# Clearing of the MoE running sum and the y_added counting that guards it on the vector, scalar and tensor engines

A Trainium2 kernel in raw Bass, reviewed for correctness before it was run.

## The reference

~~~python
import jax, jax.numpy as jnp
from jax import lax
import numpy as np
D_MODEL = 1024
BATCH = 1
SEQ = 256
DEPTH = 2
GRID_W = 64
NA_HEADS = 16
NA_HEAD_DIM = D_MODEL // NA_HEADS
WIN_H = 8
WIN_W = 16
GQA_Q_HEADS = 16
GQA_KV_HEADS = 4
GQA_HEAD_DIM = D_MODEL // GQA_Q_HEADS
ROPE_THETA = 10000.0
Q_BLOCK = 128
D_FF = D_MODEL * 7 // 2
N_EXPERTS = 8
TOP_K = 2
EPS = 1e-6
N_EVEN = (DEPTH + 1) // 2
N_ODD = DEPTH // 2
kernel_name = "hybrid_natten_axial_gqa_moe_encoder"
def rmsnorm(x, g):
    xf = x.astype(jnp.float32)
    y = xf * lax.rsqrt(jnp.mean(xf * xf, axis=-1, keepdims=True) + EPS)
    return (y * g.astype(jnp.float32)).astype(x.dtype)
def rope_1d(x, pos):
    half = x.shape[-1] // 2
    freqs = ROPE_THETA ** (-jnp.arange(half, dtype=jnp.float32) / half)
    ang = pos.astype(jnp.float32)[:, None] * freqs[None, :]
    cos = jnp.cos(ang)[:, None, :]
    sin = jnp.sin(ang)[:, None, :]
    xf = x.astype(jnp.float32)
    x1, x2 = xf[..., :half], xf[..., half:]
    out = jnp.concatenate([x1 * cos - x2 * sin, x2 * cos + x1 * sin], axis=-1)
    return out.astype(x.dtype)
def axial_rope(x, row_pos, col_pos):
    half = x.shape[-1] // 2
    return jnp.concatenate([rope_1d(x[..., :half], row_pos),
                            rope_1d(x[..., half:], col_pos)], axis=-1)
def swiglu(h, w_gate, w_up, w_down):
    return (jax.nn.silu(h @ w_gate) * (h @ w_up)) @ w_down
def neighborhood_attention(h, w_qkv, rpb, w_o):
    B, S, D = h.shape
    rows = S // GRID_W
    kh = min(WIN_H, rows)
    qkv = (h @ w_qkv).reshape(B, rows, GRID_W, 3, NA_HEADS, NA_HEAD_DIM)
    q = qkv[..., 0, :, :] * (NA_HEAD_DIM ** -0.5)
    k = qkv[..., 1, :, :]
    v = qkv[..., 2, :, :]
    cols = jnp.arange(GRID_W)
    col_start = jnp.clip(cols - WIN_W // 2, 0, GRID_W - WIN_W)
    col_idx = col_start[:, None] + jnp.arange(WIN_W)[None, :]
    col_off = col_idx - cols[:, None] + (WIN_W - 1)
    def row_step(args):
        q_r, r = args
        rs = jnp.clip(r - kh // 2, 0, rows - kh)
        k_band = lax.dynamic_slice_in_dim(k, rs, kh, axis=1)
        v_band = lax.dynamic_slice_in_dim(v, rs, kh, axis=1)
        k_nb = k_band[:, :, col_idx]
        v_nb = v_band[:, :, col_idx]
        row_off = rs + jnp.arange(kh) - r + (WIN_H - 1)
        bias = rpb[:, row_off[None, :, None], col_off[:, None, :]]
        s = jnp.einsum('bqhd,biqjhd->bhqij', q_r, k_nb).astype(jnp.float32)
        s = s + bias.astype(jnp.float32)[None]
        p = jax.nn.softmax(s.reshape(B, NA_HEADS, GRID_W, kh * WIN_W), axis=-1)
        p = p.reshape(B, NA_HEADS, GRID_W, kh, WIN_W).astype(v.dtype)
        return jnp.einsum('bhqij,biqjhd->bqhd', p, v_nb)
    o = lax.map(row_step, (q.transpose(1, 0, 2, 3, 4), jnp.arange(rows)))
    o = o.transpose(1, 0, 2, 3, 4).reshape(B, S, NA_HEADS * NA_HEAD_DIM)
    return o @ w_o
def axial_gqa(h, w_qkv, q_g, k_g, w_o):
    B, S, D = h.shape
    nq = GQA_Q_HEADS * GQA_HEAD_DIM
    nkv = GQA_KV_HEADS * GQA_HEAD_DIM
    groups = GQA_Q_HEADS // GQA_KV_HEADS
    qkv = h @ w_qkv
    q = qkv[..., :nq].reshape(B, S, GQA_Q_HEADS, GQA_HEAD_DIM)
    k = qkv[..., nq:nq + nkv].reshape(B, S, GQA_KV_HEADS, GQA_HEAD_DIM)
    v = qkv[..., nq + nkv:].reshape(B, S, GQA_KV_HEADS, GQA_HEAD_DIM)
    q = rmsnorm(q, q_g)
    k = rmsnorm(k, k_g)
    t = jnp.arange(S)
    row_pos = t // GRID_W
    col_pos = t % GRID_W
    q = axial_rope(q, row_pos, col_pos) * (GQA_HEAD_DIM ** -0.5)
    k = axial_rope(k, row_pos, col_pos)
    nb = S // Q_BLOCK
    qb = q.reshape(B, nb, Q_BLOCK, GQA_KV_HEADS, groups, GQA_HEAD_DIM).transpose(1, 0, 2, 3, 4, 5)
    def block(q_blk):
        s = jnp.einsum('bqkgd,bskd->bkgqs', q_blk, k).astype(jnp.float32)
        p = jax.nn.softmax(s, axis=-1).astype(v.dtype)
        return jnp.einsum('bkgqs,bskd->bqkgd', p, v)
    o = lax.map(block, qb)
    o = o.transpose(1, 0, 2, 3, 4, 5).reshape(B, S, nq)
    return o @ w_o
def moe_swiglu(h, w_router, w_gate, w_up, w_down):
    B, S, D = h.shape
    ht = h.reshape(B * S, D)
    logits = (ht @ w_router).astype(jnp.float32)
    top_vals, top_idx = lax.top_k(logits, TOP_K)
    gates = jax.nn.softmax(top_vals, axis=-1)
    gate_full = jnp.sum(jax.nn.one_hot(top_idx, N_EXPERTS, dtype=jnp.float32) * gates[..., None], axis=1)
    y = jnp.zeros((B * S, D), jnp.float32)
    for e in range(N_EXPERTS):
        y = y + gate_full[:, e:e + 1] * swiglu(ht, w_gate[e], w_up[e], w_down[e]).astype(jnp.float32)
    return y.astype(h.dtype).reshape(B, S, D)
def setup_inputs(seed: int = 0) -> dict:
    key = jax.random.key(seed)
    ks = jax.random.split(key, 16)
    f32 = jnp.float32
    D = D_MODEL
    nq = GQA_Q_HEADS * GQA_HEAD_DIM
    nkv = GQA_KV_HEADS * GQA_HEAD_DIM
    def w(k, shape, fan_in):
        return jax.random.normal(k, shape, f32) * (fan_in ** -0.5)
    return {
        "x": jax.random.normal(ks[0], (BATCH, SEQ, D), f32),
        "norm_g": 1.0 + 0.05 * jax.random.normal(ks[1], (DEPTH, 4, D), f32),
        "na_w_qkv": w(ks[2], (N_EVEN, D, 3 * NA_HEADS * NA_HEAD_DIM), D),
        "na_rpb": 0.02 * jax.random.normal(ks[3], (N_EVEN, NA_HEADS, 2 * WIN_H - 1, 2 * WIN_W - 1), f32),
        "na_w_o": w(ks[4], (N_EVEN, NA_HEADS * NA_HEAD_DIM, D), NA_HEADS * NA_HEAD_DIM),
        "gqa_w_qkv": w(ks[5], (N_ODD, D, nq + 2 * nkv), D),
        "gqa_q_norm": 1.0 + 0.05 * jax.random.normal(ks[6], (N_ODD, GQA_HEAD_DIM), f32),
        "gqa_k_norm": 1.0 + 0.05 * jax.random.normal(ks[7], (N_ODD, GQA_HEAD_DIM), f32),
        "gqa_w_o": w(ks[8], (N_ODD, nq, D), nq),
        "ffn_w_gate": w(ks[9], (N_EVEN, D, D_FF), D),
        "ffn_w_up": w(ks[10], (N_EVEN, D, D_FF), D),
        "ffn_w_down": w(ks[11], (N_EVEN, D_FF, D), D_FF),
        "moe_w_router": w(ks[12], (N_ODD, D, N_EXPERTS), D),
        "moe_w_gate": w(ks[13], (N_ODD, N_EXPERTS, D, D_FF), D),
        "moe_w_up": w(ks[14], (N_ODD, N_EXPERTS, D, D_FF), D),
        "moe_w_down": w(ks[15], (N_ODD, N_EXPERTS, D_FF, D), D_FF),
    }
def reference(x, norm_g, na_w_qkv, na_rpb, na_w_o, gqa_w_qkv, gqa_q_norm, gqa_k_norm, gqa_w_o,
              ffn_w_gate, ffn_w_up, ffn_w_down, moe_w_router, moe_w_gate, moe_w_up, moe_w_down):
    h = x
    for i in range(DEPTH):
        j = i // 2
        a = rmsnorm(h, norm_g[i, 0])
        if i % 2 == 0:
            a = neighborhood_attention(a, na_w_qkv[j], na_rpb[j], na_w_o[j])
        else:
            a = axial_gqa(a, gqa_w_qkv[j], gqa_q_norm[j], gqa_k_norm[j], gqa_w_o[j])
        h = h + rmsnorm(a, norm_g[i, 1])
        f = rmsnorm(h, norm_g[i, 2])
        if i % 2 == 0:
            f = swiglu(f, ffn_w_gate[j], ffn_w_up[j], ffn_w_down[j])
        else:
            f = moe_swiglu(f, moe_w_router[j], moe_w_gate[j], moe_w_up[j], moe_w_down[j])
        h = h + rmsnorm(f, norm_g[i, 3])
    return h
_drawn_inputs = setup_inputs
def setup_inputs(seed=0):
    import zlib
    import numpy as np
    out = dict(_drawn_inputs(seed))
    spreads = {}
    factors = {}
    for name, (base, spread) in spreads.items():
        noise = np.random.default_rng([zlib.crc32(name.encode()), seed]).standard_normal(out[name].shape)
        drawn = base * np.exp(spread * noise) if base else spread * noise
        out[name] = __import__('jax').numpy.asarray(drawn.astype(out[name].dtype))
    for name, factor in factors.items():
        out[name] = (out[name] * factor).astype(out[name].dtype)
    return out
~~~

## The kernel before

This version passed the check below.

Parts that the change does not touch are left out, as marked.

~~~python
from contextlib import ExitStack
import numpy as np
import concourse.bass as bass
from concourse import mybir
F32 = mybir.dt.float32
F32R = mybir.dt.float32r
I32 = mybir.dt.int32
ACT = mybir.ActivationFunctionType
ALU = mybir.AluOpType
AX = mybir.AxisListType
P = 128
D = 1024
SEQ = 256
T = SEQ // P
KC = D // P
GRID_W = 64
ROWS = SEQ // GRID_W
HEADS = 16
HD = 64
KV_HEADS = 4
WIN_H, WIN_W = 8, 16
RPB_H, RPB_W = 2 * WIN_H - 1, 2 * WIN_W - 1
D_FF = D * 7 // 2
E = 8
TOP_K = 2
EPS = 1e-6
NQ = HEADS * HD
NKV = KV_HEADS * HD
QKV1 = NQ + 2 * NKV
NORM_HEADS = HEADS + KV_HEADS
MASKED = -1e30
COLS = 512
PK = 4
RAW = 6
SPLIT = 3
STEPS = D_FF // COLS
FFN_PIECES = 6 * STEPS
# ... lines 38 to 43 left out
MAX_OVER = TOP_K * SEQ // (P + 1)
JOB_COLS = E + MAX_OVER + 1
C_IDENT, C_IOTA, C_BEFORE, C_ONES = 0, P, 2 * P, 3 * P
C_TRI = 4 * P
C_EXP = C_TRI + E * E
C_COS = C_EXP + E
C_SIN = C_COS + T * HD
C_ALL = C_SIN + T * HD
# ... lines 52 to 73 left out
def encoder_kernel(nc, x, norm_g, na_w_qkv, na_rpb, na_w_o, gqa_w_qkv, gqa_q_norm, gqa_k_norm, gqa_w_o,
# ... lines 75 to 77 left out
    with ctx:
        def sb(name, shape, dt=F32, scope=None):
            return (scope or ctx).enter_context(nc.sbuf_tensor(name, shape, dt))
        def sem(name):
            return ctx.enter_context(nc.semaphore(name))
# ... lines 83 to 85 left out
        h = sb("h", [P, T, D])
        nrm = sb("nrm", [P, T, D])
        act_hi = sb("act_hi", [P, KC, SEQ], F32R)
        act_lo = sb("act_lo", [P, KC, SEQ], F32R)
# ... lines 90 to 118 left out
        attn.close()
        ffn = ExitStack()
        hid = sb("hid", [P, T, COLS], F32, ffn)
        sil = sb("sil", [P, T, COLS], F32, ffn)
        hT_hi = sb("hT_hi", [P, 2, T, PK * P], F32R, ffn)
        hT_lo = sb("hT_lo", [P, 2, T, PK * P], F32R, ffn)
        tok_hi = sb("tok_hi", [P, T, D], F32R, ffn)
        tok_lo = sb("tok_lo", [P, T, D], F32R, ffn)
        y_sb = sb("y_sb", [P, D], F32, ffn)
        fT = sb("fT", [P, KC, SEQ], F32, ffn)
        pick = sb("pick", [P, T, P], F32R, ffn)
        pick_g = sb("pick_g", [P, T, P], F32, ffn)
        pick_gT = sb("pick_gT", [P, T, P], F32, ffn)
        wr = sb("wr", [P, KC, E], F32, ffn)
        logit = sb("logit", [P, T, E], F32, ffn)
        pair = sb("pair", [P, T, E, E], F32, ffn)
        pair2 = sb("pair2", [P, T, E, E], F32, ffn)
        chosen = sb("chosen", [P, T, E], F32, ffn)
        gate = sb("gate", [P, T, E], F32, ffn)
        pos = sb("pos", [P, T, E], F32, ffn)
        r8 = sb("r8", [P, 6, E], F32, ffn)
        r1 = sb("r1", [P, 16], F32, ffn)
        prod8 = sb("prod8", [P, T, E], F32, ffn)
        job_pos = sb("job_pos", [P, T, JOB_COLS], F32, ffn)
        job_gate = sb("job_gate", [P, T, JOB_COLS], F32, ffn)
        cur = sb("cur", [P, 2, T], F32, ffn)
        over_f = sb("over_f", [P, 1 + MAX_OVER], F32, ffn)
        over = sb("over", [P, 1 + MAX_OVER], I32, ffn)
        ffn.close()
        ps = ctx.enter_context(nc.psum_tensor("ps", [P, 8, COLS], F32))
        landed = [sem(f"piece_landed_{i}") for i in range(RAW)]
        hi_ready, lo_ready, piece_used = sem("hi_ready"), sem("lo_ready"), sem("piece_used")
        x_in, cst_in, gain_in = sem("x_in"), sem("cst_in"), [sem("gain_in_0"), sem("gain_in_1")]
        bias_in, bias_masked, qk_gain_in, wr_in = sem("bias_in"), sem("bias_masked"), sem("qk_gain_in"), sem("wr_in")
        gain_used = sem("gain_used")
        sumsq_ready, meansq_ready, std_ready = sem("sumsq_ready"), sem("meansq_ready"), sem("std_ready")
        nrm_ready, nrm_turned, act_hi_ready, act_ready = (
            sem("nrm_ready"), sem("nrm_turned"), sem("act_hi_ready"), sem("act_ready"))
        h_ready = sem("h_ready")
        dve_chain = sem("dve_chain")
        qkv_ready, qkv_kept = [sem("qkv0_ready"), sem("qkv1_ready")], [sem("qkv0_kept"), sem("qkv1_kept")]
        att = [{n: sem(f"{n}_{i}") for n in (
            "scores_ready", "biased", "max_ready", "exp_ready", "probs_ready", "probs_turned", "pT_ready",
            "o_ready", "o_hi_ready", "o_split")} for i in range(2)]
        proj_ready = sem("proj_ready")
        heads_ms, heads_std, heads_ready, heads_turned, heads_kept = (
            sem("heads_ms"), sem("heads_std"), sem("heads_ready"), sem("heads_turned"), sem("heads_kept"))
        f0 = {n: sem(f"ffn_{n}") for n in ("gu", "silu", "hid", "turned", "hT_hi", "hT", "y")}
        fj = {n: sem(f"job_{n}") for n in ("gu", "silu", "hid", "turned", "hT_hi", "hT", "y")}
        tok_hi_ready, tok_ready, fT_ready, logits_ready = (
            sem("tok_hi_ready"), sem("tok_ready"), sem("fT_ready"), sem("logits_ready"))
        logits_kept, logits_exp, chosen_ready, pos_ready, over_ready = (
            sem("logits_kept"), sem("logits_exp"), sem("chosen_ready"), sem("pos_ready"), sem("over_ready"))
        cur_ready, pick_ready, gathered, x_hi_ready, x_ready = (
            sem("cur_ready"), sem("pick_ready"), sem("gathered"), sem("x_hi_ready"), sem("x_ready"))
        pick_turned, pickT_ready, y_kept, scattered, y_added = (
            sem("pick_turned"), sem("pickT_ready"), sem("y_kept"), sem("scattered"), sem("y_added"))
        sum_cleared, out_stored = sem("sum_cleared"), sem("out_stored")
        def rows_of(ap):
            return ap.rearrange("p b (r c) -> p b r c", c=GRID_W)[:, :, :, ::-1]
        def outputs(layer, u, acts):
            a, t = u // 2, u % 2
            dst = acts[:, 2 * a:2 * a + 2, t * P:(t + 1) * P]
            src = ps[:, 6 + u % 2, 0:2 * P].rearrange("p (b n) -> p b n", b=2)
            if layer == 0:
                return dst.rearrange("p b (r c) -> p b r c", c=GRID_W), rows_of(src)
            return dst, src
        def w_piece(w, k0, c0):
            return w[k0:k0 + PK * P, c0:c0 + COLS].rearrange("(b p) n -> p b n", p=P)
        def columns_then_halves(w, width):
            return [(w, half * PK * P, c0) for c0 in range(0, width, COLS) for half in range(2)]
        def swiglu_pieces(w_gate, w_up, w_down):
            pieces = []
            for s in range(STEPS + 1):
                if s < STEPS:
                    for w in (w_gate, w_up):
                        pieces += [(w, half * PK * P, s * COLS) for half in range(2)]
                if s >= 1:
                    pieces += [(w_down, (s - 1) * COLS, half * COLS) for half in range(2)]
            return pieces
        front = (columns_then_halves(na_w_qkv[0], 3 * D) + columns_then_halves(na_w_o[0], D)
                 + swiglu_pieces(ffn_w_gate[0], ffn_w_up[0], ffn_w_down[0])
                 + columns_then_halves(gqa_w_qkv[0], QKV1) + columns_then_halves(gqa_w_o[0], D))
        assert len(front) == J0 and FFN_PIECES % RAW == 0 and FFN_PIECES % SPLIT == 0
        block = ctx.enter_context(nc.Block())
        @block.sync
        def _(sp):
            def load(n, src, job=0):
                if not isinstance(n, int) or n >= RAW or not isinstance(job, int):
                    sp.wait_ge(lo_ready, job * FFN_PIECES + n - RAW + 1)
                sp.dma_start(raw[:, n % RAW, :, :], src).then_inc(landed[n % RAW], 16)
            def load_expert(job, expert):
                pieces = swiglu_pieces(moe_w_gate[0, expert], moe_w_up[0, expert], moe_w_down[0, expert])
                for i, piece in enumerate(pieces):
                    load(J0 + i, w_piece(*piece), job)
            sp.dma_start(h[:], x[0].rearrange("(t p) d -> p t d", p=P)).then_inc(x_in, 16)
            for n, piece in enumerate(front):
                load(n, w_piece(*piece))
            with sp.Fori(0, E) as e:
                load_expert(e, e)
            sp.wait_ge(over_ready, 1)
            n_over = sp.value_load(over[0:1, 0:1], min_val=0, max_val=MAX_OVER)
            with sp.If(n_over > 0):
                with sp.Fori(0, n_over) as i:
                    e = sp.value_load(over[0:1, bass.ds(i + 1, 1)], min_val=0, max_val=E - 1)
                    load_expert(i + E, e)
            for t in range(T):
                sp.wait_ge(h_ready, 4 * T - T + t + 1)
                sp.dma_start(out[0, t * P:(t + 1) * P, :], h[:, t, :]).then_inc(out_stored, 16)
            sp.wait_ge(out_stored, 16 * T)
        @block.gpsimd
        def _(pool):
            def load_gain(k):
                if k >= 2:
                    pool.wait_ge(gain_used, k - 1)
# ... lines 234 to 265 left out
        def _(act):
# ... lines 267 to 278 left out
            def sum_squares(k, t, src):
                act.activation(nrm[:, t, :], src, ACT.Square, accum_out=sumsq[:, t:t + 1]).then_inc(sumsq_ready, 1)
            def pre_norm(k, turned, bank):
                for t in range(T):
# ... lines 283 to 370 left out
            for t in range(T):
                act.wait_ge(heads_ms, t + 1)
                act.activation(head_std[:], head_ms[:], ACT.Sqrt).then_inc(heads_std, 1)
                act.wait_ge(heads_turned, t + 1)
                act.activation(qT[:, :, t * P:(t + 1) * P],
                               ps[:, 0:2, :].rearrange("p b (c n) -> p (b c) n", c=4), ACT.Copy).then_inc(heads_kept, 1)
                act.activation(kT[:, 0:KV_HEADS, t * P:(t + 1) * P],
                               ps[:, 2, :].rearrange("p (c n) -> p c n", c=4), ACT.Copy).then_inc(heads_kept, 1)
            split_until(O1 + SPLIT)
            attention(1)
            split_until(J0)
            act.wait_ge(proj_ready, 2)
            post_norm(5, 0)
            split_until(J0 + SPLIT)
            pre_norm(6, 12, 4)
            for t in range(T):
                act.wait_ge(nrm_ready, T * 3 + t + 1)
                act.activation(tok_hi[:, t, :], nrm[:, t, :], ACT.Copy).then_inc(tok_hi_ready, 1)
            for b in range(2 * T):
                t, c = b // 2, b % 2
                act.wait_ge(nrm_turned, 12 + b + 1)
                act.activation(fT[:, 4 * c:4 * c + 4, t * P:(t + 1) * P],
                               ps[:, 4 + b, :].rearrange("p (c n) -> p c n", c=4), ACT.Copy).then_inc(fT_ready, 1)
            act.wait_ge(logits_kept, 1)
            for t in range(T):
                act.activation(gate[:, t, :], logit[:, t, :], ACT.Exp, bias=r1[:, t:t + 1]).then_inc(logits_exp, 1)
            def keep_gathered(j):
                act.wait_ge(gathered, j + 1)
                act.activation(act_hi[:, :, 0:P], ps[:, 6:8, :].rearrange("p b (c n) -> p (b c) n", c=4), ACT.Copy
                               ).then_inc(x_hi_ready, 1)
            def expert_job(j):
                split_at[0] = max(J0, J0 + SPLIT if isinstance(j, int) else J0)
                split_until(J0 + SPLIT, j)
                act.wait_ge(pick_turned, j + 1)
                if not isinstance(j, int):
                    act.wait_ge(scattered, j)
                act.activation(pick_gT[:], ps[:, 1, 0:T * P].rearrange("p (t n) -> p t n", t=T), ACT.Copy
                               ).then_inc(pickT_ready, 1)
                for s in range(STEPS):
                    split_until(J0 + 6 * s + (4 if s else 6), j)
                    act.wait_ge(fj["gu"], j * STEPS + s + 1)
                    act.activation(sil[:, 0, :], ps[:, 2 * (s % 2), :], ACT.Silu).then_inc(fj["silu"], 1)
                    split_until(J0 + min(6 * s + 8, FFN_PIECES), j)
                    act.wait_ge(fj["turned"], j * STEPS + s + 1)
                    act.activation(hT_hi[:, 0, 0, :], ps[:, 2 * (s % 2), :], ACT.Copy).then_inc(fj["hT_hi"], 1)
                keep_gathered(j + 1)
                act.wait_ge(fj["y"], j + 1)
                act.activation(y_sb[:], ps[:, 4:6, :].rearrange("p b n -> p (b n)"), ACT.Copy).then_inc(y_kept, 1)
            keep_gathered(0)
            expert_job(0)
            with act.Fori(1, E) as j:
                expert_job(j)
            act.wait_ge(over_ready, 1)
            n_over = act.value_load(over[0:1, 0:1], min_val=0, max_val=MAX_OVER)
            with act.If(n_over > 0):
                with act.Fori(0, n_over) as i:
                    expert_job(i + E)
            act.wait_ge(y_added, (n_over + E) * T)
            for t in range(T):
                act.activation(fT[:, 4 * t:4 * t + 4, :].rearrange("p c n -> p (c n)"), nrm[:, t, :], ACT.Square,
                               accum_out=sumsq[:, t:t + 1]).then_inc(sumsq_ready, 1)
            for t in range(T):
                root(7, t)
        @block.vector
        def _(dve):
            split_at = [0]
            links = [0]
            def link(ins):
                links[0] += 1
                ins.then_inc(dve_chain, 1)
                dve.wait_ge(dve_chain, links[0])
            def split_until(end, job=None):
                for n in range(split_at[0], end):
                    base = 0 if job is None else job
                    dve.wait_ge(hi_ready, base * FFN_PIECES + n + 1)
                    dve.tensor_tensor(w_lo[:, n % SPLIT], raw[:, n % RAW], w_hi[:, n % SPLIT].bitcast(F32),
                                      ALU.subtract).then_inc(lo_ready, 1)
                split_at[0] = end
            def deviation(k, t):
                dve.wait_ge(sumsq_ready, T * k + t + 1)
                dve.tensor_scalar(meansq[:, t:t + 1], sumsq[:, t:t + 1], 1.0 / D, EPS, ALU.mult, ALU.add
                                  ).then_inc(meansq_ready, 1)
            def inverse(k, t):
                dve.wait_ge(std_ready, T * k + t + 1)
                link(dve.reciprocal(rstd[:, t:t + 1], std[:, t:t + 1]))
            def pre_norm(k, bank):
                dve.wait_ge(gain_in[0], 16 * (k // 2 + 1))
                for t in range(T):
                    deviation(k, t)
                for t in range(T):
                    inverse(k, t)
                    dve.scalar_tensor_tensor(nrm[:, t, :], h[:, t, :], rstd[:, t:t + 1], gain[:, 0, :],
                                             ALU.mult, ALU.mult).then_inc(nrm_ready, 1)
                dve.wait_ge(nrm_ready, T * (k // 2 + 1))
                dve.sem_inc(gain_used, 1)
                if k == 6:
                    return
                for b in range(2 * T):
                    t, c = b // 2, b % 2
                    dve.wait_ge(act_hi_ready, 2 * T * (k // 2) + b + 1)
                    dst = (slice(None), slice(4 * c, 4 * c + 4), slice(t * P, (t + 1) * P))
                    dve.tensor_tensor(act_lo[dst], ps[:, bank + b, :].rearrange("p (c n) -> p c n", c=4),
                                      act_hi[dst].bitcast(F32), ALU.subtract).then_inc(act_ready, 1)
            def post_norm(k, src):
                dve.wait_ge(gain_in[1], 16 * (k // 2 + 1))
                for t in range(T):
                    deviation(k, t)
                for t in range(T):
                    inverse(k, t)
                    link(dve.scalar_tensor_tensor(nrm[:, t, :], src(t), rstd[:, t:t + 1], gain[:, 1, :],
                                                  ALU.mult, ALU.mult))
                    dve.tensor_tensor(h[:, t, :], h[:, t, :], nrm[:, t, :], ALU.add).then_inc(h_ready, 1)
                dve.sem_inc(gain_used, 1)
            def from_banks(bank):
                return lambda t: ps[:, bank + 2 * t:bank + 2 * t + 2, :].rearrange("p b n -> p (b n)")
# ... lines 486 to 593 left out
            for t in range(T):
                dve.wait_ge(tok_hi_ready, t + 1)
                dve.tensor_tensor(tok_lo[:, t, :], nrm[:, t, :], tok_hi[:, t, :].bitcast(F32), ALU.subtract
                                  ).then_inc(tok_ready, 1)
            def over_pairs(ap):
# ... lines 599 to 614 left out
            link(dve.tensor_tensor(gate[:], gate[:], chosen[:], ALU.mult))
            link(dve.tensor_reduce(r1[:, 2:2 + T], gate[:], AX.X, ALU.add))
            link(dve.reciprocal(r1[:, 4:4 + T], r1[:, 2:2 + T]))
            for t in range(T):
                link(dve.tensor_scalar(gate[:, t, :], gate[:, t, :], r1[:, 4 + t:5 + t], None, ALU.mult))
            dve.wait_ge(pos_ready, 1)
            link(dve.tensor_scalar(pos[:], ps[:, 1, 0:T * E].rearrange("p (t e) -> p t e", t=T), 1.0, None, ALU.add))
            link(dve.tensor_tensor(pos[:], pos[:], chosen[:], ALU.mult))
            link(dve.tensor_scalar(pos[:], pos[:], -1.0, None, ALU.add))
            link(dve.memset(job_pos[:], -1.0))
            link(dve.memset(job_gate[:], 0.0))
            link(dve.tensor_copy(job_pos[:, :, 0:E], pos[:]))
            link(dve.tensor_copy(job_gate[:, :, 0:E], gate[:]))
            full, before, mine = r8[:, 0, :], r8[:, 1, :], r8[:, 2, :]
            link(dve.tensor_scalar(full, ps[:, 1, T * E:(T + 1) * E], float(P), None, ALU.is_gt))
            link(dve.tensor_tensor(pair[:, 0], full.unsqueeze(1).to_broadcast([P, E, E]), tri, ALU.mult))
            link(dve.tensor_reduce(before, pair[:, 0], AX.X, ALU.add))
            link(dve.tensor_reduce(over_f[:, 0:1], full, AX.X, ALU.add))
            far = 1000.0
            link(dve.tensor_scalar(pos[:], pos[:], far - P, None, ALU.add))
            for i in range(MAX_OVER):
                link(dve.tensor_scalar(mine, before, float(i), None, ALU.is_equal))
                link(dve.tensor_tensor(mine, mine, full, ALU.mult))
                link(dve.tensor_tensor(r8[:, 3, :], mine, cst[:, C_EXP:C_EXP + E], ALU.mult))
                link(dve.tensor_reduce(over_f[:, 1 + i:2 + i], r8[:, 3, :], AX.X, ALU.add))
                for src, dst in ((pos, job_pos), (gate, job_gate)):
                    link(dve.tensor_tensor(prod8[:], src[:], mine.unsqueeze(1).to_broadcast([P, T, E]), ALU.mult))
                    link(dve.tensor_reduce(dst[:, :, E + i:E + i + 1], prod8[:], AX.X, ALU.add))
            link(dve.tensor_scalar(job_pos[:, :, E:E + MAX_OVER], job_pos[:, :, E:E + MAX_OVER], -far, None, ALU.add))
            dve.tensor_copy(over[:], over_f[:]).then_inc(over_ready, 1)
            def build_pick(j):
                if not isinstance(j, int) or j > 0:
                    dve.wait_ge(pick_turned, j)
                column = bass.ds(j, 1)
                dve.tensor_copy(cur[:, 0, :].unsqueeze(2), job_pos[:, :, column]).then_inc(cur_ready, 1)
                dve.tensor_copy(cur[:, 1, :].unsqueeze(2), job_gate[:, :, column]).then_inc(cur_ready, 1)
                dve.wait_ge(cur_ready, 2 * j + 2)
                iota = cst[:, C_IOTA:C_IOTA + P]
                for t in range(T):
                    dve.tensor_scalar(pick[:, t, :], iota, cur[:, 0, t:t + 1], None, ALU.is_equal
                                      ).then_inc(pick_ready, 1)
                    dve.tensor_scalar(pick_g[:, t, :], iota, cur[:, 0, t:t + 1], cur[:, 1, t:t + 1],
                                      ALU.is_equal, ALU.mult).then_inc(pick_ready, 1)
            def keep_gathered(j):
                dve.wait_ge(x_hi_ready, j + 1)
                dve.tensor_tensor(act_lo[:, :, 0:P], ps[:, 6:8, :].rearrange("p b (c n) -> p (b c) n", c=4),
                                  act_hi[:, :, 0:P].bitcast(F32), ALU.subtract).then_inc(x_ready, 1)
            def add_outputs(j):
                dve.wait_ge(scattered, j + 1)
                for t, b in enumerate((4, 2)):
                    dve.tensor_tensor(nrm[:, t, :], nrm[:, t, :],
                                      ps[:, b:b + 2, :].rearrange("p b n -> p (b n)"), ALU.add).then_inc(y_added, 1)
            def expert_job(j):
                first = isinstance(j, int)
                split_at[0] = J0 + SPLIT if first else J0
                split_until(J0 + SPLIT, j)
                if not first:
                    dve.wait_ge(y_added, T * j - T)
                    add_outputs(j - 1)
                for s in range(STEPS):
                    split_until(J0 + 6 * s + (4 if s else 6), j)
                    dve.wait_ge(fj["silu"], j * STEPS + s + 1)
                    dve.tensor_tensor(hid[:, 0, :], sil[:, 0, :], ps[:, 2 * (s % 2) + 1, :], ALU.mult
                                      ).then_inc(fj["hid"], 1)
                    if s == STEPS - 1:
                        build_pick(j + 1)
                    split_until(J0 + min(6 * s + 8, FFN_PIECES), j)
                    dve.wait_ge(fj["hT_hi"], j * STEPS + s + 1)
                    dve.tensor_tensor(hT_lo[:, 0, 0, :], ps[:, 2 * (s % 2), :], hT_hi[:, 0, 0, :].bitcast(F32),
                                      ALU.subtract).then_inc(fj["hT"], 1)
                keep_gathered(j + 1)
            build_pick(0)
            dve.wait_ge(nrm_turned, 16)
            dve.wait_ge(tok_ready, T)
            dve.memset(nrm[:], 0.0).then_inc(sum_cleared, 1)
            dve.wait_ge(sum_cleared, 1)
            keep_gathered(0)
            expert_job(0)
            with dve.Fori(1, E) as j:
                expert_job(j)
            n_over = dve.value_load(over[0:1, 0:1], min_val=0, max_val=MAX_OVER)
            with dve.If(n_over > 0):
                with dve.Fori(0, n_over) as i:
                    expert_job(i + E)
            dve.wait_ge(y_added, (n_over + (E - 1)) * T)
            add_outputs(n_over + (E - 1))
            post_norm(7, lambda t: nrm[:, t, :])
        @block.tensor
        def _(pe):
            def product(out, hi, lo, slot, b, start, stop):
                wh, wl = w_hi[:, slot, b, :], w_lo[:, slot, b, :]
                pe.matmul(out, hi, wh, start=start, stop=False)
                pe.matmul(out, hi, wl, start=False, stop=False)
                return pe.matmul(out, lo, wh, start=False, stop=stop)
            def take(n, job=None):
                pe.wait_ge(lo_ready, (0 if job is None else job * FFN_PIECES) + n + 1)
            def turn_norm(k, bank):
                if k == 0:
                    pe.wait_ge(cst_in, 16)
                for t in range(T):
                    pe.wait_ge(nrm_ready, T * (k // 2) + t + 1)
                    for c in range(KC):
                        ins = pe.transpose(ps[:, bank + 2 * t + c // 4, (c % 4) * P:(c % 4 + 1) * P],
                                           nrm[:, t, c * P:(c + 1) * P], ident)
                        if c % 4 == 3:
                            ins.then_inc(nrm_turned, 1)
            def token_product(n0, chunks, banks):
                for j in range(chunks):
                    for half in range(2):
                        n = n0 + 2 * j + half
                        take(n)
                        for b in range(PK):
                            c = PK * half + b
                            for t in range(T):
                                tok = slice(t * P, (t + 1) * P)
                                last = product(ps[:, banks(t, j), :], act_hi[:, c, tok], act_lo[:, c, tok],
                                               n % SPLIT, b, c == 0, c == KC - 1)
                        last.then_inc(piece_used, 1)
                return last
            def attention(i, kv_chunk, value):
                s = att[i]
                units = 2 * HEADS // 4
                for u in range(units + 2):
                    if u < units:
                        a, t = u // 2, u % 2
                        if u >= 2:
                            if i == 0:
                                pe.wait_ge(s["biased"], 2 * (u - 1))
                            else:
                                pe.wait_ge(s["exp_ready"], u - 1)
                        for b in range(2):
                            for par in range(2):
                                head = 4 * a + 2 * b + par
                                rows = slice(par * HD, (par + 1) * HD)
                                last = pe.matmul(ps[:, 2 * (u % 2) + par, b * SEQ:(b + 1) * SEQ],
                                                 qT[rows, head // 2, t * P:(t + 1) * P],
                                                 kT[rows, kv_chunk(head), :], start=True, stop=True)
                        last.then_inc(s["scores_ready"], 1)
                    if 1 <= u <= units:
                        pe.wait_ge(s["probs_ready"], u)
                        if u >= 2:
                            pe.wait_ge(s["pT_ready"], u - 1)
# ... lines 757 to 846 left out
            turn_norm(4, 0)
            pe.wait_ge(act_ready, 6 * T)
            token_product(Q1, QKV1 // COLS, lambda t, j: 2 * j + t)
            pe.wait_ge(piece_used, O1)
            pe.sem_inc(qkv_ready[1], 1)
            pe.wait_ge(qkv_kept[1], T)
            for t in range(T):
                pe.wait_ge(heads_ready, 2 * t + 2)
                if t > 0:
                    pe.wait_ge(heads_kept, 2 * t)
                for c in range(KC):
                    pe.transpose(ps[:, c // 4, (c % 4) * P:(c % 4 + 1) * P], qkv[:, t, c * P:(c + 1) * P], ident)
                for g in range(KV_HEADS):
                    last = pe.transpose(ps[:, 2, g * P:(g + 1) * P], kdup[:, g].rearrange("p a d -> p (a d)"), ident)
                last.then_inc(heads_turned, 1)
            pe.wait_ge(heads_kept, 2 * T)
            v_at = NQ + NKV
            attention(1, lambda head: head // 4,
                      lambda c, head: qkv[:, c, v_at + (head // 4) * HD:v_at + (head // 4 + 1) * HD])
            pe.wait_ge(att[1]["o_split"], 8)
            token_product(O1, 2, lambda t, j: 2 * t + j)
            pe.wait_ge(piece_used, J0)
            pe.sem_inc(proj_ready, 1)
            turn_norm(6, 4)
            pe.wait_ge(wr_in, 16)
            pe.wait_ge(fT_ready, 2 * T)
            for t in range(T):
                for c in range(KC):
                    last = pe.matmul(ps[:, 0, t * E:(t + 1) * E], fT[:, c, t * P:(t + 1) * P], wr[:, c, :],
                                     start=(c == 0), stop=(c == KC - 1))
            last.then_inc(logits_ready, 1)
            pe.wait_ge(chosen_ready, 1)
            before, ones = cst[:, C_BEFORE:C_BEFORE + P], cst[:, C_ONES:C_ONES + P]
            pe.matmul(ps[:, 1, 0:E], before, chosen[:, 0, :], start=True, stop=True)
            pe.matmul(ps[:, 1, E:2 * E], ones, chosen[:, 0, :], start=True, stop=False)
            pe.matmul(ps[:, 1, E:2 * E], before, chosen[:, 1, :], start=False, stop=True)
            pe.matmul(ps[:, 1, 2 * E:3 * E], ones, chosen[:, 0, :], start=True, stop=False)
            pe.matmul(ps[:, 1, 2 * E:3 * E], ones, chosen[:, 1, :], start=False, stop=True).then_inc(pos_ready, 1)
            def gather(j):
                pe.wait_ge(pick_ready, 4 * j + 4)
                for c in range(KC):
                    o = ps[:, 6 + c // 4, (c % 4) * P:(c % 4 + 1) * P]
                    for t in range(T):
                        pe.matmul(o, tok_hi[:, t, c * P:(c + 1) * P], pick[:, t, :], start=(t == 0), stop=False)
                        last = pe.matmul(o, tok_lo[:, t, c * P:(c + 1) * P], pick[:, t, :], start=False,
                                         stop=(t == T - 1))
                last.then_inc(gathered, 1)
            def turn_pick():
                for t in range(T):
                    last = pe.transpose(ps[:, 1, t * P:(t + 1) * P], pick_g[:, t, :], ident)
                last.then_inc(pick_turned, 1)
            def expert_job(j):
                pe.wait_ge(x_ready, j + 1)
                for s in range(STEPS):
                    n = J0 + first_piece(s)
                    q = 2 * (s % 2)
                    if s == 1:
                        pe.wait_ge(y_added, T * j)
                    for m in range(4):
                        if s == 0 and m == 2:
                            pe.wait_ge(pickT_ready, j + 1)
                        take(n + m, j)
                        for b in range(PK):
                            c = PK * (m % 2) + b
                            last = product(ps[:, q + m // 2, :], act_hi[:, c, 0:P], act_lo[:, c, 0:P],
                                           (n + m) % SPLIT, b, c == 0, c == KC - 1)
                        last.then_inc(piece_used, 1)
                        if m == 1 and s >= 1:
                            turn_hidden(j, s - 1)
                    pe.wait_ge(piece_used, j * FFN_PIECES + n + 4)
                    pe.sem_inc(fj["gu"], 1)
                    if s >= 1:
                        pe.wait_ge(fj["hT"], j * STEPS + s)
                        for half in range(2):
                            down(n + 4 + half, j, lambda t: 4, s - 1, half, 0, 1)
                turn_hidden(j, STEPS - 1)
                gather(j + 1)
                pe.wait_ge(fj["hT"], j * STEPS + STEPS)
                for half in range(2):
                    last = down(J0 + FFN_PIECES - 2 + half, j, lambda t: 4, STEPS - 1, half, 0, 1)
                pe.wait_ge(piece_used, j * FFN_PIECES + J0 + FFN_PIECES)
                pe.sem_inc(fj["y"], 1)
                pe.wait_ge(y_kept, j + 1)
                for t, bank in enumerate((4, 2)):
                    for half in range(2):
                        last = pe.matmul(ps[:, bank + half, :], pick_gT[:, t, :],
                                         y_sb[:, half * COLS:(half + 1) * COLS], start=True, stop=True)
                last.then_inc(scattered, 1)
                turn_pick()
            def turn_hidden(j, s):
                pe.wait_ge(fj["hid"], j * STEPS + s + 1)
                for b in range(PK):
                    last = pe.transpose(ps[:, 2 * (s % 2), b * P:(b + 1) * P], hid[:, 0, b * P:(b + 1) * P], ident)
                last.then_inc(fj["turned"], 1)
            pe.wait_ge(tok_ready, T)
            pe.wait_ge(over_ready, 1)
            gather(0)
            turn_pick()
            expert_job(0)
            with pe.Fori(1, E) as j:
                expert_job(j)
            n_over = pe.value_load(over[0:1, 0:1], min_val=0, max_val=MAX_OVER)
            with pe.If(n_over > 0):
                with pe.Fori(0, n_over) as i:
                    expert_job(i + E)
_INS = ["x", "norm_g", "na_w_qkv", "na_rpb", "na_w_o", "gqa_w_qkv", "gqa_q_norm", "gqa_k_norm", "gqa_w_o",
        "ffn_w_gate", "ffn_w_up", "ffn_w_down", "moe_w_router", "moe_w_gate", "moe_w_up", "moe_w_down"]
def kernel(**inputs):
    import concourse.bacc as bacc
    from concourse.bass_utils import run_bass_kernel_spmd
    nc = bacc.Bacc("TRN2", target_bir_lowering=False, num_devices=1)
    arrays, args = {}, []
    for name in _INS:
        a = np.ascontiguousarray(inputs[name])
        arrays[f"in_{name}"] = a
        args.append(nc.dram_tensor(f"in_{name}", a.shape, mybir.dt.from_np(a.dtype), kind="ExternalInput").ap())
    arrays["in_consts"] = constants()
    args.append(nc.dram_tensor("in_consts", (P, C_ALL), F32, kind="ExternalInput").ap())
    args.append(nc.dram_tensor("out_0", (1, SEQ, D), F32, kind="ExternalOutput").ap())
# ... lines 966 to 969 left out
~~~

## The change

The MoE running sum lives in `nrm`, which is zeroed once before the expert jobs add into it. The change drops the private `sum_cleared` semaphore and its wait, and clears `nrm` in T pieces that each increment `y_added`. The clear then counts as one extra round of T increments, and every wait on `y_added` moves up by T. VectorE can go from the clear to the first gathered tokens without stopping for the memset to finish.

~~~diff
--- before.py
+++ after.py
@@ -172,9 +172,9 @@
         cur_ready, pick_ready, gathered, x_hi_ready, x_ready = (
             sem("cur_ready"), sem("pick_ready"), sem("gathered"), sem("x_hi_ready"), sem("x_ready"))
         pick_turned, pickT_ready, y_kept, scattered, y_added = (
             sem("pick_turned"), sem("pickT_ready"), sem("y_kept"), sem("scattered"), sem("y_added"))
-        sum_cleared, out_stored = sem("sum_cleared"), sem("out_stored")
+        out_stored = sem("out_stored")
         def rows_of(ap):
             return ap.rearrange("p b (r c) -> p b r c", c=GRID_W)[:, :, :, ::-1]
         def outputs(layer, u, acts):
             a, t = u // 2, u % 2
@@ -424,9 +424,9 @@
             n_over = act.value_load(over[0:1, 0:1], min_val=0, max_val=MAX_OVER)
             with act.If(n_over > 0):
                 with act.Fori(0, n_over) as i:
                     expert_job(i + E)
-            act.wait_ge(y_added, (n_over + E) * T)
+            act.wait_ge(y_added, (n_over + (E + 1)) * T)
             for t in range(T):
                 act.activation(fT[:, 4 * t:4 * t + 4, :].rearrange("p c n -> p (c n)"), nrm[:, t, :], ACT.Square,
                                accum_out=sumsq[:, t:t + 1]).then_inc(sumsq_ready, 1)
             for t in range(T):
@@ -668,9 +668,9 @@
                 first = isinstance(j, int)
                 split_at[0] = J0 + SPLIT if first else J0
                 split_until(J0 + SPLIT, j)
                 if not first:
-                    dve.wait_ge(y_added, T * j - T)
+                    dve.wait_ge(y_added, T * j)
                     add_outputs(j - 1)
                 for s in range(STEPS):
                     split_until(J0 + 6 * s + (4 if s else 6), j)
                     dve.wait_ge(fj["silu"], j * STEPS + s + 1)
@@ -685,19 +685,19 @@
                 keep_gathered(j + 1)
             build_pick(0)
             dve.wait_ge(nrm_turned, 16)
             dve.wait_ge(tok_ready, T)
-            dve.memset(nrm[:], 0.0).then_inc(sum_cleared, 1)
-            dve.wait_ge(sum_cleared, 1)
+            for t in range(T):
+                dve.memset(nrm[:, t, :], 0.0).then_inc(y_added, 1)
             keep_gathered(0)
             expert_job(0)
             with dve.Fori(1, E) as j:
                 expert_job(j)
             n_over = dve.value_load(over[0:1, 0:1], min_val=0, max_val=MAX_OVER)
             with dve.If(n_over > 0):
                 with dve.Fori(0, n_over) as i:
                     expert_job(i + E)
-            dve.wait_ge(y_added, (n_over + (E - 1)) * T)
+            dve.wait_ge(y_added, (n_over + E) * T)
             add_outputs(n_over + (E - 1))
             post_norm(7, lambda t: nrm[:, t, :])
         @block.tensor
         def _(pe):
@@ -900,9 +900,9 @@
                 for s in range(STEPS):
                     n = J0 + first_piece(s)
                     q = 2 * (s % 2)
                     if s == 1:
-                        pe.wait_ge(y_added, T * j)
+                        pe.wait_ge(y_added, T * j + T)
                     for m in range(4):
                         if s == 0 and m == 2:
                             pe.wait_ge(pickT_ready, j + 1)
                         take(n + m, j)
~~~

## The check

The check is the build for the chip, then a run in the instruction-level simulator with its race detector on. The run must end, and the outputs must be finite and agree with the reference within bounds. The ways it can end:

A. it passes
B. a data race: two accesses to the same memory (SBUF, PSUM or DRAM) that nothing orders, a PSUM bank conflict among them
C. a semaphore race: a wait that different increments can meet, or an increment or clear that is not ordered with a wait and can change what the wait sees
D. deadlock or hang: instructions wait on each other for ever, whether the build finds the cycle, the simulator stops, or the run times out
E. NaN or inf turns up in an output or on the way
F. wrong values: finite, but they differ from the reference by more than the check allows
G. a read of memory that was never written or still holds another tile's data, or an access out of bounds
H. the build refuses the kernel: no space, an operand or instruction that the hardware rules do not allow, or a check of the builder such as low-precision accumulation
I. the chip stops the program with an error

## The review, before the run

T is 2 and E is 8. MAX_OVER is 2*256 // 129 = 3, so there are 8 to 11 jobs.

**y_added, total count.** The two memsets give 2. `add_outputs` runs once per job: at the head of jobs 1 to E-1+n_over for the job before, and once more after the loops. That is E+n_over calls of 2 increments, so the final value is 2*(n_over+E+1). ACT waits for exactly `(n_over + (E + 1)) * T`. With n_over=0 that is 18 against 2+16. With n_over=3 it is 24 against 2+22. The wait is reachable and cannot be met early.

**DVE, first add after the clear.** This is the place that deserves the least trust, because the explicit `sum_cleared` wait is gone. The Trainium skill's VectorE page says program order alone does not make a same-engine read after write safe. The next touch of `nrm` is `add_outputs(0)` in job 1, behind `dve.wait_ge(y_added, T * j)`, which is 2. Only the memsets can have incremented by then, so both have completed. Between the clear and that point DVE writes `act_lo`, `w_lo`, `hid`, `hT_lo`, `cur`, `pick` and `pick_g`, and neither reads nor writes `nrm`.

**DVE, later adds.** At job j the clear and j-1 earlier adds give 2+2(j-1) = 2j, which is the threshold. For overflow jobs j = i+E: at i=0 the wait is 16, which is 2 plus seven adds. The wait before the last add is `(n_over + E) * T`, which is 2 plus n_over+E-1 adds. All are exact.

**PE, reuse of banks 2 to 5.** The scatter of job j-1 fills banks 4, 5, 2 and 3, and DVE reads them in `add_outputs(j-1)`. PE next writes banks 2 and 3 at s=1, and banks 4 and 5 in `down`, also from s=1. The guard is now `T * j + T`, the clear plus j adds. An unshifted T*j would have released PE one add too soon, but this site was moved too. At s=0 PE uses banks 0 and 1, and bank 1 is still guarded by `pickT_ready`.

**Semaphore ordering.** Only DVE increments `y_added`. The adds of job j need `scattered` at j+1, which PE raises after its s=1 wait in job j. No later increment can satisfy an earlier PE wait. DVE waits for the previous round before each new one. Nothing clears the semaphore.

**Deadlock.** PE's job 0 now waits for 2 where it used to wait for 0. DVE issues the memsets before `keep_gathered(0)`, and PE already needs the resulting `x_ready` to enter job 0. The memsets wait only for `nrm_turned` and `tok_ready`, both of which precede this in PE and DVE order. There is no cycle.

**Memset against earlier readers of nrm.** PE's transposes are covered by `nrm_turned` at 16. ACT's `tok_hi` reads are covered by `tok_hi_ready`, which DVE awaits before `tok_lo`. DVE's own `tok_lo` reads are covered by `dve.wait_ge(tok_ready, T)`. These waits stay in front of both memsets.

**Coverage and values.** `nrm[:, t, :]` for t=0,1 covers the whole [P, T, D] tile in F32. The two writes are disjoint, and the arithmetic is unchanged.

**Other effects of the removed wait.** `keep_gathered(0)` reads banks 6 and 7 after `x_hi_ready`, and PE's gather precedes ACT's copy. Earlier uses of `act_lo` are ordered through PE. None of this depended on `sum_cleared`.

**Final norm.** ACT squares `nrm` after the full count. DVE's `post_norm(7, ...)` waits for `sumsq_ready` for both t before it overwrites `nrm`, so the last adds are ordered before that through ACT.

**Build.** The shown code has no remaining use of `sum_cleared`. The register expressions `T * j` and `T * j + T` have the same form as others already built, such as `j * STEPS + s + 1`. The remaining doubt is a use of either semaphore in the omitted lines, which belong mostly to earlier phases.

Chances: A 94%, B 1.5%, C 1.5%, D 1%, E 0.3%, F 0.7%, G 0.3%, H 0.5%, I 0.2%.

Forecast: A

## The result

The version passed the check.

## Which parts matter

Each of these was run through the same check:

- the change without its part at lines 176 to 176 (from `sum_cleared, out_stored = sem("sum_cleared"), sem("out_stored")`) of the kernel before: passed the check
- the change without its part at lines 428 to 428 (from `act.wait_ge(y_added, (n_over + E) * T)`) of the kernel before: failed with a data race ("RaceCondition: Single-core race (core 0) / WRITE(nrm) without proper synchronization with prior op READ(nrm) which is Activation instruction #773, but this WRITE is only synchronized with Activation instructions through #772. / Prior Instruction I-2134 : ACT Activation wait:S[y_added]>=R[Activation_tmp_2131] out=[dt.float32@fT_set:[[2048, 128], [1, 1024]], dt.float32@small_set:[[64, 128], [1, 1]]] in=[dt.float32@nrm_set:[[2048, 128], [1, 1024]], 0, 1, 0] func=ActivationFunctionType.Square  update:S[sumsq_ready]++1")

## Why

The change makes the clear of `nrm` the first round of `y_added`. Every threshold on that semaphore then has to rise by T = 2 to stand for the same number of adds as before, and all four waits in the change did.

**The final read on ACT.** The two memsets give 2, and E + n_over calls of `add_outputs` give 2 each. The final value is 2*(n_over + E + 1), and ACT now waits for `act.wait_ge(y_added, (n_over + (E + 1)) * T)`. The old threshold, `(n_over + E) * T`, is now reached by the clear plus all adds but the last.

The run without this part decides the matter. It failed with `WRITE(nrm) without proper synchronization with prior op READ(nrm)`, and the read was an ACT Square waiting on `S[y_added]`. In the code the first square after that wait is the one for t=0, so the read is most likely that one.

The message does not name the write, but the code points to the last `add_outputs`. That add's own wait, `dve.wait_ge(y_added, (n_over + E) * T)`, has the same value as ACT's old threshold. After that value nothing orders ACT's squares against that add. The writes in `post_norm(7, ...)` come after `sumsq_ready`, so they follow the squares. A sum of squares taken this early would also lack the last job's output; the run stopped at the race, so no wrong values were shown.

**The first add on DVE.** `sum_cleared` used to hold DVE until the memset was done. Now `dve.wait_ge(y_added, T * j)` in job 1 asks for 2, and only the memsets can have given it. Between them DVE does not touch `nrm`. With the old `T * j - T` the wait would ask for 0 and guard nothing at job 1, and from job 2 on it would lag one add. Not run.

**Later adds.** Before the add issued in job j the count is 2 + 2*(j - 1) = 2j, which is the threshold. The last add needs 2*(n_over + E), which is the clear plus n_over + E - 1 adds.

**Banks 2 to 5 on PE.** The scatter fills them, DVE reads them in `add_outputs`, and PE reuses them from s == 1. `pe.wait_ge(y_added, T * j + T)` asks for the clear plus j adds, so the read of the previous job's scatter is over. With `T * j` this wait would pass one add early.

Whether that would fail is not run. `take` also waits on `lo_ready`, and DVE issues the split of piece J0 + 3 after that add, which may order the two by itself.

**No deadlock from the new count.** In job 0 PE waits for 2. DVE issues the memsets before `keep_gathered(0)`, whose `x_ready` PE needs before it enters job 0.

**The declaration.** The run that kept the `sum_cleared` semaphore passed, so removing it is tidying.

The evidence does not settle which of the other three shifted waits are needed one by one. The counts above hold for any n_over from 0 to 3.

## On a chip

A simulator pass does not show the chip's timing, nor whether anything but these waits keeps DVE's `nrm` accesses apart there. The VectorE page of the Trainium skill says that program order alone does not make a read after a write on that engine safe; here every add waits for the previous round of `y_added`, so the adds into `nrm` do not lean on program order. No chip run is shown.

## The review in hindsight

The forecast was right. The step that decided it was the full count: "the final value is 2*(n_over+E+1). ACT waits for exactly `(n_over + (E + 1)) * T`", with the note that it "cannot be met early". The run without that line failed with a race at exactly this wait, which bears the step out.

Two smaller points remain. The review put its least trust in the first DVE add after the clear, while the only place that a run shows to be fragile is the ACT read at the end. It did not work out what the old ACT threshold would have allowed.

It also wrote that "An unshifted T*j would have released PE one add too soon". That is true of the wait itself, but PE also waits in `take` for `lo_ready`, and from piece J0 + 3 on DVE issues those splits after the add. The review did not ask whether that already orders the bank reuse. This does not affect the verdict.

## What to carry to other kernels

When one more event is counted on an existing semaphore, list every wait on it on every engine and work out each threshold again: a wait that must come after the new event rises by its count, and one that must pass before the event must not. Check the last consumer with the final total: here one wait left at its old value let ACT read the sum beside the last add, and the race detector stopped the run. Where a dedicated wait on the same engine is removed, find the semaphore wait that now stands between the write and its next use, because the Trainium skill's VectorE page says that program order does not make a read after a write safe.
